# A change to a kernel

A Trainium2 kernel in raw Bass. Each change is traced through the code before it is run; then its result is given, and at the end why.

## The inputs

From the reference program:

~~~python
D_MODEL = 1024
BATCH = 1
SEQ = 256
DEPTH = 2
GRID_W = 64
CTX_LEN = 256
EPS = 1e-6
ROPE_THETA = 10000.0
Q_BLOCK = 128
FOURIER_WIDTH = D_MODEL // 4
FOURIER_GROUPS = 4
FOURIER_GROUP_DIM = FOURIER_WIDTH // FOURIER_GROUPS
DIFF_WIDTH = D_MODEL - FOURIER_WIDTH
DIFF_HEAD_DIM = 64
DIFF_V_DIM = 2 * DIFF_HEAD_DIM
DIFF_HEADS = DIFF_WIDTH // DIFF_V_DIM
IN_WIDTH_EVEN = 3 * DIFF_WIDTH + FOURIER_WIDTH
ATTN_SCALE = DIFF_HEAD_DIM ** -0.5
LAMBDA_STD = 0.1
CONV_WIDTH = 31
D_FF = -(-8 * D_MODEL // (3 * 256)) * 256
HEAD_DIM = 64
CONV_CH = 256
CONV_WIDTH_2 = 3
HGRN_HEADS = 4
HGRN_DK = 64
HGRN_DV = 64
HGRN_QK = HGRN_HEADS * HGRN_DK
HGRN_WIDTH = HGRN_HEADS * HGRN_DV
CHUNK = 64
FOX_HEADS = 8
FOX_WIDTH = FOX_HEADS * HEAD_DIM
MIX_WIDTH = CONV_CH + HGRN_WIDTH + FOX_WIDTH
MIX_IN_SIZES = (CONV_CH, CONV_CH, CONV_CH,
                HGRN_QK, HGRN_QK, HGRN_WIDTH, HGRN_WIDTH,
                FOX_WIDTH, FOX_WIDTH, FOX_WIDTH, FOX_HEADS)
D_FF_2 = 2816
def setup_inputs(seed=0):
    out = dict(first_inputs(seed))
    for name, value in second_inputs(seed + 1).items():
        if name != "x":
            out[name + "_2"] = value
    return out
def setup_inputs(seed=0):
    import zlib
    import numpy as np
    out = dict(_drawn_inputs(seed))
    spreads = {}
    factors = {'ev_lambda_q2': 8.0,
     'od_pw1_b': 6.774,
     'od_dw_b': 3.988,
     'od_ln_b': 5.133,
     'od_pw2_b': 3.319,
     'ffn1_norm_2': 3.728,
     'hgrn_out_gain_2': 7.802,
     'fox_q_gain_2': 8.0,
     'fox_k_gain_2': 8.0,
     'ffn2_norm_2': 5.632}
    for name, (base, spread) in spreads.items():
        noise = np.random.default_rng([zlib.crc32(name.encode()), seed]).standard_normal(out[name].shape)
        drawn = base * np.exp(spread * noise) if base else spread * noise
        out[name] = __import__('jax').numpy.asarray(drawn.astype(out[name].dtype))
    for name, factor in factors.items():
        out[name] = (out[name] * factor).astype(out[name].dtype)
    return out
~~~

## The kernel

This version passes the check below. Parts that the changes do not touch are left out, as marked.

~~~python
from contextlib import ExitStack
import numpy as np
import concourse.bass as bass
from concourse import mybir
F32 = mybir.dt.float32
F32R = mybir.dt.float32r
U8 = mybir.dt.uint8
ALU = mybir.AluOpType
ACT = mybir.ActivationFunctionType
AX = mybir.AxisListType
P = 128
D = 1024
KD = D // P
T = 2
S = T * P
# ... lines 16 to 18 left out
HALF = 256
CH = 2 * HALF
SLAB = 2048
RING = 4
# ... lines 23 to 25 left out
GRID_W, ROPE_THETA, HD = 64, 10000.0, 64
# ... lines 27 to 73 left out
    def up(self, name, key=0, step=1):
        assert (name, key) not in self.table, (name, key)
        shared = SEMAPHORE.get(name, name)
        self.n[shared] = self.n.get(shared, 0) + step
        self.table[name, key] = self.n[shared]
        return self.sem(name), step
    def at(self, name, key=0):
        return self.sem(name), 1 if self.known is None else self.known[name, key]
def row_tiles(w):
    return w.rearrange("(k p) n -> p k n", p=P)
def weight_slabs(A):
    slabs, first, dense = [], {}, []
# ... lines 86 to 94 left out
    def add(parts, split=True):
# ... lines 96 to 100 left out
    def up_slab(wa, ca, wb, cb, half):
        va, vb = row_tiles(wa), row_tiles(wb)
        ks = slice(4 * half, 4 * half + 4)
        def parts(slot):
            v = slot[:, :].rearrange("p (k n) -> p k n", k=4)
            return [(v[:, :, 0:HALF], va[:, ks, ca:ca + HALF]), (v[:, :, HALF:CH], vb[:, ks, cb:cb + HALF])]
# ... lines 107 to 113 left out
        first[name] = len(dense)
# ... lines 115 to 130 left out
        first[name] = len(dense)
# ... lines 132 to 198 left out
DOWNS = [(4, 0), (NC, 1), (4, 0), (NC, 1), (NC, None), (4, None), (NC, None), (NC, None), (4, None), (NC, None)]
SHIFTED = {0: (0, 2), 1: (1, 0), 2: (1, 2)}
# ... lines 201 to 203 left out
GAINS = {3: "ffn1_0", 4: "mix2_0", 5: "ffn2_0", 6: "ffn1_1", 7: "mix2_1", 8: "ffn2_1"}
# ... lines 205 to 213 left out
def program(nc, A, out, known):
    ctx = ExitStack()
    with ctx:
        counts = Counts(nc, ctx, known)
        up, at = counts.up, counts.at
# ... lines 219 to 231 left out
        XTh = place("XTh", [P, KD, S], F32R)
# ... lines 233 to 235 left out
        FULL = place("FULL", [P, KD, S])
# ... lines 237 to 243 left out
        COLS = place("COLS", [P, A["cols"].shape[1]])
        CS = place("CS", [P, KD, 32])
        MODS = place("MODS", [P, 2, 4, KD])
# ... lines 247 to 252 left out
        ST = place("ST", [P, 64])
# ... lines 254 to 261 left out
        bank = [ctx.enter_context(nc.psum_tensor(f"bank{b}", [P, 512], F32)) for b in range(8)]
        acc = [[bank[4 + 2 * t + n] for n in range(2)] for t in range(T)]
        tok = [slice(t * P, (t + 1) * P) for t in range(T)]
# ... lines 265 to 278 left out
        QT = tile_at("QT", [P, HEADS1, S], ht_at + 36864)
        ROPE = tile_at("ROPE", [P, T, 2, 32], ht_at + 43008)
        LQ = tile_at("LQ", [P, 4, HD], ht_at + 43520)
        KT = [tile_at(f"KT{i}", [P, 2, 2 * S], (gate_at + 4096, tmp_at + 12288, row_at)[i]) for i in range(3)]
        TURNED = [tile_at(f"turned{n}", [P, T, 4, 32], row_at + 1024 * n) for n in range(4)]
# ... lines 284 to 336 left out
        def col(name, n=KD):
            return COLS[:, vec[name]:vec[name] + n]
        slabs, first, dense = weight_slabs(A)
# ... lines 340 to 347 left out
        def turn_bank(p, t, h):
            return bank[6 + h] if p - 1 in MIXES and t else bank[2 + 2 * t + h]
        def two_first(p):
            return p in (0, 1, 2, 3)
        o_cx, o_cb, o_cc, o_hq, o_hf, o_hv, o_hg, o_fq, o_fk, o_fv = 0, 256, 512, 768, 1024, 1280, 1536, 1792, 2304, 2816
        def tensor_engine(pe):
# ... lines 354 to 361 left out
            def half_chunk(d, half, groups, signal=True, between=None):
                r = ready(d)
                for k in range(4):
                    if between is not None and k == 2:
                        between()
                    kk = 4 * half + k
                    wh, wl = hi[r][:, k * CH:(k + 1) * CH], lo[r][:, k * CH:(k + 1) * CH]
                    for b, h, l, t in groups:
                        last = three(b[:, :], h[:, kk, tok[t]], l[:, kk, tok[t]], wh, wl, kk == 0, kk == KD - 1)
# ... lines 371 to 396 left out
            def half_turn(l, mod, h, b):
                shifts = [u for u in ADA_HALVES if u[1] not in (2, 5)]
                i = shifts.index((l, mod, h))
                if i:
                    pl, pm, ph = shifts[i - 1]
                    pe.wait_ge(*at("mods", (pl, pm, ph, "full")))
# ... lines 403 to 417 left out
            def turn_half(mod, h):
                pe.wait_ge(*at("row", (0, mod, h)))
                for k in range(4):
                    kk = 4 * h + k
                    last = pe.matmul(bank[2 + mod][:, 2 * kk:2 * kk + 2], ROW[0:98, mod * CH + k * P:mod * CH + (k + 1) * P],
# ... lines 423 to 450 left out
            def diff_scores(u):
# ... lines 452 to 454 left out
                for c in range(2):
                    cs = slice(c * HD, (c + 1) * HD)
                    last = pe.matmul(bank[scored[u % 2][c]][:, :], QT[cs, h, tok[t]], KT[h // 2][cs, h % 2, :], start=True,
# ... lines 458 to 480 left out
            x_groups_in = [(bank[t], XTh, XTl, t) for t in range(T)]
# ... lines 482 to 493 left out
            half_chunk(d + 2, 0, [(bank[2 + t], XTh, XTl, t) for t in range(T)])
            half_chunk(d + 3, 1, [(bank[2 + t], XTh, XTl, t) for t in range(T)])
# ... lines 496 to 584 left out
            def fourier_rows(t):
                r = ready(first["down0"])
                for n in range(2):
                    kk = 2 * DOWN0[0] + n
                    sh, sl = XTh[:, kk, tok[t]], XTl[:, kk, tok[t]]
# ... lines 590 to 622 left out
            def normed_first(p):
                return p in SHIFTED or p == 3
            def turn(p, t):
                rows = XN if p in SHIFTED else X
                if p in SHIFTED:
# ... lines 628 to 632 left out
                for h in range(2):
                    b = turn_bank(p, t, h)
# ... lines 635 to 637 left out
                    last.then_inc(*up("turned", (p, t, h)))
            def down(p, xh, xl, late, order=None, before=None, after=None, head=None):
                nslab, d = DOWNS[p][0], first[f"down{p}"]
                order = order or range(nslab)
                def products(s, t):
                    r = (d + s) % RING
                    for n in range(2):
                        kk = 2 * order[s] + n
                        sh, sl = xh[:, kk, tok[t]], xl[:, kk, tok[t]]
                        w = [(hi[r][:, n * D + m * 512:n * D + m * 512 + 512], lo[r][:, n * D + m * 512:n * D + m * 512 + 512])
                             for m in range(2)]
                        begin, end = s == 0 and n == 0, s == nslab - 1 and n == 1
# ... lines 650 to 655 left out
                for s in range(1 if p == 0 else 0, nslab - 3):
# ... lines 657 to 670 left out
                for s in range(nslab - 3, nslab):
# ... lines 672 to 678 left out
                products(nslab - 3, 1).then_inc(*up("used", d + nslab - 3))
                if p < 9 and not normed_first(p):
                    turn(p, 0)
                products(nslab - 2, 1).then_inc(*up("used", d + nslab - 2))
                if normed_first(p):
                    turn(p, 0)
                products(nslab - 1, 1).then_inc(*up("used", d + nslab - 1))
            def columns_ready(p, t, half):
                pe.wait_ge(*at("xt_hi", (p, t, half)))
                pe.wait_ge(*at("xt_lo", (p, t, half)))
            def first_chunk(p):
                d = first[f"up{p}"]
                def products(half, t):
                    r = (d + half) % RING
                    for k in range(4):
                        kk = 4 * half + k
                        last = three(bank[t][:, :], XTh[:, kk, tok[t]], XTl[:, kk, tok[t]],
                                     hi[r][:, k * CH:(k + 1) * CH], lo[r][:, k * CH:(k + 1) * CH], kk == 0, kk == KD - 1)
# ... lines 697 to 708 left out
            def first_chunks(p, between, after):
                d = first[f"up{p}"]
                def products(c, half, t):
                    r = (d + 2 * c + half) % RING
                    for k in range(4):
                        if (c, t, k) == (1, 0, 2):
                            pe.wait_ge(*at("lo", d + 2 * c + half))
                        kk = 4 * half + k
                        last = three(bank[2 * c + t][:, :], XTh[:, kk, tok[t]], XTl[:, kk, tok[t]],
                                     hi[r][:, k * CH:(k + 1) * CH], lo[r][:, k * CH:(k + 1) * CH], kk == 0, kk == KD - 1)
# ... lines 719 to 740 left out
            def x_groups(c):
                return [(bank[2 * (c % 2) + t], XTh, XTl, t) for t in range(T)]
            def ffn(p):
# ... lines 744 to 765 left out
                for c in range(2 if normed_first(p) else 1, NC):
# ... lines 767 to 770 left out
                    if p in SHIFTED:
# ... lines 772 to 783 left out
                if p in SHIFTED:
                    pe.wait_ge(*at("gate_full", (*FFN_GATE[p], 1)))
                if p == 0:
                    pe.wait_ge(*at("mods", (1, 1, 0, "full")))
# ... lines 788 to 795 left out
            down(0, XTh, XTl, last_pair, DOWN0, before_w_out)
# ... lines 797 to 855 left out
            pe.wait_ge(*at("mods", (1, 4, 1, "full")))
            down(2, XTh, XTl, gate_here, before=before_pw2)
# ... lines 858 to 874 left out
            def hgrn_products(l, i, lhs, rhs, b):
                for h in range(HG_H):
                    for t in range(T):
                        part = slice((h % 2) * HD, (h % 2 + 1) * HD)
                        o = (2 * t + h // 2) * P
                        last = pe.matmul(bank[b + h % 2][:, o:o + P], lhs[part, h // 2, tok[t]],
                                         rhs[part, h // 2, tok[t]], start=True, stop=True)
                last.then_inc(*up("hg_prod", (l, i)))
            def hgrn_cross(l, b):
                for h in range(HG_H):
                    part = slice((h % 2) * HD, (h % 2 + 1) * HD)
                    o = h // 2 * P
                    last = pe.matmul(bank[b + h % 2][:, o:o + P], K1[part, h // 2, tok[0]], Q1[part, h // 2, tok[1]],
# ... lines 888 to 920 left out
            def fox_scores(l, i):
                b0 = 2 if i % 2 else 4
                places = [(t, (t + 1) * P, 0 if t else 2 * P) for t in (1, 0)]
                for t, n, o in places:
                    for x in range(2):
                        part = slice(64 * x, 64 * x + HD)
                        pe.matmul(bank[b0 + x][:, o:o + n], QKT[part, i, tok[t]], QKT[part, 4 + i, 0:n], start=(t == 1), stop=False)
# ... lines 928 to 930 left out
                for t, n, o in places:
                    for x in range(2):
                        rows, one = slice(64 * x, 64 * x + 64), 2 * i + x
                        last = pe.matmul(bank[b0 + x][:, o:o + n], SEL[rows, one:one + 1].broadcast_to([64, P]),
# ... lines 935 to 960 left out
            def mix(p):
# ... lines 962 to 964 left out
                for k in range(KD):
                    o = 32 * (k % 4)
                    last = pe.matmul(bank[7][o:o + 32, 0:S], WF[:, k, :], FULL[:, k, :], start=(k < 4), stop=(k >= 4),
                                     tile_position=(0, o))
                last.then_inc(*up("fox_parts", l))
                for s in range(2, 12):
# ... lines 971 to 977 left out
                    if s == 2:
                        pe.wait_ge(*at("masks"))
                        pe.wait_ge(*at("fox_zrow", l))
                        for t in range(T):
                            last = pe.matmul(bank[7][:, S + t * FOX_H:S + (t + 1) * FOX_H], SG[:, 0, tok[t]],
# ... lines 983 to 1016 left out
                def gate_columns(t):
                    for k in range(KD):
                        wh, wl = hi[r][:, k * HALF:(k + 1) * HALF], lo[r][:, k * HALF:(k + 1) * HALF]
                        last = three(bank[t][:, 0:HALF], XTh[:, k, tok[t]], XTl[:, k, tok[t]], wh, wl, k == 0, k == KD - 1)
# ... lines 1021 to 1030 left out
                def result(s, t, parts=(0, 1)):
# ... lines 1032 to 1034 left out
                    for n in parts:
                        kk = 2 * s + n
                        sh, sl = XTh[:, kk, tok[t]], XTl[:, kk, tok[t]]
# ... lines 1038 to 1085 left out
        def scalar_engine(act):
            def split(d):
                if d >= len(dense):
                    return
                g, r = dense[d], d % RING
                act.wait_ge(*at(f"landed{g % RAW}", (g, 1)))
                if d >= RING:
                    act.wait_ge(*at("used", d - RING))
                act.activation(hi[r][:, :], raw[g % RAW][:, :], ACT.Copy).then_inc(*up("hi", d))
# ... lines 1095 to 1098 left out
            def bias_rows(l, mod):
                act.dma_start(GATE[:, int(mod == 5), :],
                              A["ada_b"][l, mod * D:(mod + 1) * D].partition_broadcast(P)).then_inc(*up(f"bias{mod}", l, 16))
            def high(name, i, dst, src, made):
                act.wait_ge(*made)
                act.activation(dst, src, ACT.Copy).then_inc(*up(name, i))
# ... lines 1105 to 1110 left out
            act.activation(CS[:, :, 0:2], col("c", 2 * KD).rearrange("p (c k) -> p k c", c=2), ACT.Silu).then_inc(*up("cs"))
            junk = FULL[:, 0:4, :].rearrange("p k s -> p (k s)")
            def squares(n, src, loaded):
                act.wait_ge(*at(loaded))
                for t in range(T):
# ... lines 1116 to 1118 left out
                    act.activation(ST[:, o:o + 1], ST[:, o:o + 1], ACT.Sqrt, scale=1.0 / D,
                                   bias=col("eps", 1)).then_inc(*up("std_in", (n, t)))
# ... lines 1121 to 1127 left out
            for h in range(2):
# ... lines 1129 to 1134 left out
                for i in (2 * h, 2 * h + 1):
                    high("x_hi", i, XTh[:, 2 * i:2 * i + 2, :], FULL[:, 2 * i:2 * i + 2, :], at("x_full", 2 * i + 1))
# ... lines 1137 to 1157 left out
            def heads(n, b):
                i = (n - 3) // 2
                dst, scale = (QT[:, 2 * n:2 * n + 2, :], HD ** -0.5) if n < 3 else                     (KT[i][:, :, S:2 * S], 1.0) if n % 2 else (KT[i][:, :, 0:S], 1.0)
                act.wait_ge(*at("heads_turned", n))
                act.activation(dst, b[:, :].rearrange("p (h s) -> p h s", h=2), ACT.Copy,
                               scale=scale).then_inc(*up("heads_act", n))
# ... lines 1164 to 1166 left out
            for i in range(4):
                high("c_hi", i, CTXh[:, 2 * i:2 * i + 2, :], FULL[:, 2 * i:2 * i + 2, :], at("c_full", 2 * i + 1))
# ... lines 1169 to 1201 left out
            def diff_softmax(u):
# ... lines 1203 to 1207 left out
                for c, pb in ((0, P0[j]), (1, P1[j])):
                    act.activation(pb[:, :], bank[scored[j][c]][:, :], ACT.Exp, bias=st[:, c:c + 1],
# ... lines 1210 to 1224 left out
            def pair_norm(i, n):
                ss = SS[:, :, 2 * i:2 * i + 2 * n]
                act.wait_ge(*at("diff_sq", 4 * (i + n) - 1))
                act.activation(ss, ss, ACT.Sqrt, scale=1.0 / VD, bias=col("eps", 1)).then_inc(*up("diff_std", i))
# ... lines 1229 to 1236 left out
            def o_high(i):
                k = 2 * (i % 2)
                high("o_hi", i, XTh[:, 2 * i:2 * i + 2, :], OT[:, k:k + 2, :], at("o_full", i))
# ... lines 1240 to 1259 left out
            split(d + 12)
            o_high(1)
            split(d + 13)
            o_high(2)
            loaded_for = []
            def table(func, key):
                if loaded_for:
                    act.wait_ge(*at("table", loaded_for[-1]))
                act.activation(TABLE[:, :], col("eps", 1), func).then_inc(*up("table", key))
                loaded_for.append(key)
            def rows(p, t):
                if p != 3 and p not in SHIFTED:
                    return
                st = ST[:, 2 + t:3 + t] if p == 3 else ST[:, t:t + 1]
                act.wait_ge(*at("added", (p, t)))
                act.activation(XN[:, t, :], X[:, t, :], ACT.Square, accum_out=st).then_inc(*up("sq", (p, t)))
                act.wait_ge(*at("sq", (p, t)))
                act.activation(st, st, ACT.Sqrt, scale=1.0 / D, bias=col("eps", 1)).then_inc(*up("std", (p, t)))
            def turn(p, t):
# ... lines 1279 to 1292 stand in the diff
                if p < 9:
                    table(ACT.Sqrt, (p, "sqrt"))
                for s in range(nslab - 3):
                    if late is not None and s == 0:
                        late()
                    split(d + s + RING)
                    if after:
                        after(s)
                rows(p, 0)
                if two_first(p):
                    split(d + nslab - 3 + RING)
                if p < 9:
                    turn(p, 0)
                if not two_first(p):
                    split(d + nslab - 3 + RING)
                split(d + nslab - 2 + RING)
                if two_first(p):
                    split(d + nslab - 1 + RING)
                rows(p, 1)
            def first_chunk(p):
                d = first[f"up{p}"]
                turn(p, 1)
                if not two_first(p):
                    split(d - 1 + RING)
                if p not in SHIFTED:
# ... lines 1318 to 1321 left out
                    act.activation(ST[:, 0:T], ST[:, 0:T], ACT.Sqrt, scale=1.0 / D, bias=col("eps", 1)).then_inc(*up("std2", p))
# ... lines 1323 to 1325 left out
            def ffn(p):
# ... lines 1327 to 1331 left out
                for c in range(NC):
                    if c == 0:
                        first_chunk(p)
                        if p not in SHIFTED:
# ... lines 1336 to 1347 left out
                    for t in range(T):
                        act.activation(SG[:, t, :], bank[2 * (c % 2) + t][:, 0:HALF], ACT.Silu,
                                       scale=1.0 if p in SHIFTED else ST[:, t:t + 1]).then_inc(*up("gated_ffn", (f, c, t)))
# ... lines 1351 to 1386 left out
            junk2 = FULL[:, 0:4, :].rearrange("p k s -> p (k s)")
            for t in range(T):
# ... lines 1389 to 1391 left out
                act.activation(junk2, CV[:, t, :], ACT.Square, bias=LN[:, t, 5:6],
                               accum_out=LN[:, t, 6:7]).then_inc(*up("ln_sq", t))
                act.wait_ge(*at("ln_sq", t))
                act.activation(LN[:, t, 7:8], LN[:, t, 6:7], ACT.Sqrt, scale=1.0 / D,
                               bias=col("eps", 1)).then_inc(*up("ln_std", t))
            table(ACT.Silu, "ln_silu")
            for i in range(4):
                act.wait_ge(*at("ln_turned", i))
                for k in (2 * i, 2 * i + 1):
                    last = act.activation(FULL[:, k, :], bank[i][:, (k % 2) * S:(k % 2 + 1) * S], ACT.Silu,
                                          scale=col("od_ln_g")[:, k:k + 1], bias=col("od_ln_b")[:, k:k + 1])
                last.then_inc(*up("ln_silu", i))
                high("ln_hi", i, XTh[:, 2 * i:2 * i + 2, :], FULL[:, 2 * i:2 * i + 2, :], at("ln_silu", i))
# ... lines 1405 to 1410 left out
            def fox_key(l, i, b):
                act.wait_ge(*at("fox_turned", (l, 2 + i)))
                act.activation(QKT[:, 4 + 2 * i:6 + 2 * i, :], bank[b][:, :].rearrange("p (k s) -> p k s", k=2),
                               ACT.Identity, scale=col(f"foxk{l}", 1)).then_inc(*up("fox_k", (l, i)))
# ... lines 1415 to 1420 left out
            def fox_softmax(l, i):
                b0 = 2 if i % 2 else 4
                act.wait_ge(*at("fox_low", (l, i)))
                for x in range(2):
                    if i >= 2:
                        act.wait_ge(*at("fox_pturned", (l, i - 2, x)))
                    for t in (1, 0):
                        n, o = (t + 1) * P, 0 if t else 2 * P
                        last = act.activation(FP[i % 2][x][:, o:o + n], bank[b0 + x][:, o:o + n], ACT.Exp,
                                              bias=fox_stat(i, 3 * x + (0 if t else 2), 1), accum_out=fox_stat(i, 6 + 2 * x + t, 1))
# ... lines 1431 to 1436 left out
            def fox_values(l, i):
# ... lines 1438 to 1441 left out
                for t in range(T):
                    last = act.activation(YR[:, t, HALF + 2 * i * HD:HALF + (2 * i + 1) * HD],
                                          bank[6][:, 3 * P + t * HD:3 * P + (t + 1) * HD], ACT.Identity,
                                          scale=fox_stat(i, 6 + t, 1))
                last.then_inc(*up("fox_oa", (l, i)))
            def mix(p):
                l, d = MIXES[p], first[f"up{p}"]
                def rows_of(c):
                    act.wait_ge(*at("used", d + 2 * c + 1))
                    act.activation(mix_columns(0, c), bank[2 * (c % 2)][:, :].rearrange("p (x n) -> p x n", x=2),
                                   ACT.Identity, scale=ST[:, 0:1]).then_inc(*up("um_act", (l, c)))
# ... lines 1453 to 1462 left out
                act.activation(K2[:, :, :], PZ[:, :, :], ACT.Sigmoid, scale=-1.0).then_inc(*up("hg_sig", l))
                split(d + 6)
                act.wait_ge(*at("fox_abs", l))
                act.activation(FZ[:, 3, :, :], FZ[:, 2, :, :], ACT.Exp, scale=-1.0).then_inc(*up("fox_e", l))
                act.wait_ge(*at("hg_abs", l))
                act.activation(PM[:, :, :], PX[:, :, :], ACT.Exp, scale=0.5)
                act.activation(PN[:, :, :], PA[:, :, :], ACT.Exp, scale=-1.0)
                act.wait_ge(*at("hg_sig", l))
                act.activation(PZ[:, :, :], PB[:, :, :], ACT.Exp, scale=-1.0).then_inc(*up("hg_e", l))
# ... lines 1472 to 1479 left out
                act.activation(NCT[:, :], bank[7][:, 0:S], ACT.Copy, scale=-1.0).then_inc(*up("fox_high", l))
# ... lines 1481 to 1517 left out
                for t in range(T):
                    last = act.activation(GS[:, t, :], bank[t][:, 0:HALF], ACT.Silu, scale=ST[:, t:t + 1])
                last.then_inc(*up("hg_silu", l))
                table(ACT.Exp, (l, "fox_exp"))
                high("y_hi", (l, 0), XTh[:, 0:2, :], CBT[:, :, :], at("c3_out", l))
# ... lines 1523 to 1536 left out
                high("y_hi", (l, 1), XTh[:, 2:4, :], bank[4][:, :].rearrange("p (k s) -> p k s", k=2), at("y_turned", (l, 1)))
# ... lines 1538 to 1542 left out
                high("y_hi", (l, 2), XTh[:, 4:6, :], bank[2][:, :].rearrange("p (k s) -> p k s", k=2), at("y_turned", (l, 2)))
                split(d + 16)
                fox_values(l, 3)
                high("y_hi", (l, 3), XTh[:, 6:8, :], bank[3][:, :].rearrange("p (k s) -> p k s", k=2), at("y_turned", (l, 3)))
# ... lines 1547 to 1551 left out
        def vector_engine(dve):
            def split(d):
                if d >= len(dense):
                    return
                g, r = dense[d], d % RING
                dve.wait_ge(*at(f"landed{g % RAW}", (g, 1)))
                if d >= RING:
                    dve.wait_ge(*at("used", d - RING))
                dve.wait_ge(*at("hi", d))
                dve.tensor_tensor(lo[r][:, :], raw[g % RAW][:, :], hi[r][:, :].bitcast(F32), ALU.subtract).then_inc(*up("lo", d))
            def split_first(d):
                g, r = dense[d], d % RING
                dve.wait_ge(*at(f"landed{g % RAW}", (g, 1)))
                dve.wait_ge(*at("used", d - RING))
                dve.wait_ge(*at("hi", d))
                dve.tensor_tensor(lo[r][:, 0:SLAB // 2], raw[g % RAW][:, 0:SLAB // 2], hi[r][:, 0:SLAB // 2].bitcast(F32),
                                  ALU.subtract).then_inc(*up("lo_first", d))
# ... lines 1569 to 1572 left out
            def ada_mods(l, mod, b):
# ... lines 1574 to 1576 left out
                bias = COLS[:, o:o + KD]
                dve.wait_ge(*at("ada_turned", (l, mod)))
                dve.tensor_tensor(MODS[:, l, n, :], sums[:, :, 0], bias, ALU.add).then_inc(*up("mods", (l, n, 0)))
                if n % 2:
                    gain = col(f"mix{l}" if n == 1 else f"ffn{l}")
                    dve.wait_ge(*at("mods", (l, n, 0)))
                    dve.scalar_tensor_tensor(out=MODS[:, l, n, :], in0=MODS[:, l, n, :], scalar=1.0, in1=gain, op0=ALU.add,
                                             op1=ALU.mult).then_inc(*up("mods", (l, n, 1)))
            def ada_quarter(l, mod, s):
# ... lines 1586 to 1598 left out
                for k in range(4):
                    kk = 4 * (s % 2) + k
                    if kk == 0:
                        m = dve.tensor_scalar(part, w[:, k, :], CS[:, kk, 0:1], None, ALU.mult)
                    else:
                        dve.wait_ge(*at("ada_part", (l, mod, h, kk - 1)))
                        m = dve.scalar_tensor_tensor(out=part, in0=w[:, k, :], scalar=CS[:, kk, 0:1], in1=part, op0=ALU.mult,
                                                     op1=ALU.add)
                    m.then_inc(*up("ada_part", (l, mod, h, kk)))
            def half_mods(l, mod, h, b):
                n, ks = (0, 1, None, 2, 3)[mod], slice(4 * h, 4 * h + 4)
                sums = b[:, 0:2 * KD].rearrange("p (k c) -> p k c", c=2)
                o = vec[f"ada_b{l}"] + mod * KD
                bias = COLS[:, o + 4 * h:o + 4 * h + 4]
                dve.wait_ge(*at("ada_turned", (l, mod, h)))
                if n % 2 == 0:
                    dve.tensor_tensor(MODS[:, l, n, ks], sums[:, ks, 0], bias, ALU.add).then_inc(*up("mods", (l, mod, h, "full")))
                    return
                gain = col(f"mix{l}" if n == 1 else f"ffn{l}")
                dve.tensor_tensor(MODS[:, l, n, ks], sums[:, ks, 0], bias, ALU.add).then_inc(*up("mods", (l, mod, h, "sum")))
                dve.wait_ge(*at("mods", (l, mod, h, "sum")))
                dve.scalar_tensor_tensor(out=MODS[:, l, n, ks], in0=MODS[:, l, n, ks], scalar=1.0, in1=gain[:, ks], op0=ALU.add,
                                         op1=ALU.mult).then_inc(*up("mods", (l, mod, h, "full")))
            def half_gate(l, mod, h, b):
                part = GATE[:, int(mod == 5), h * 512:(h + 1) * 512]
                dve.wait_ge(*at(f"bias{mod}", l))
                dve.wait_ge(*at("gate_sum", (l, mod, h)))
                dve.tensor_tensor(part, b[:, :], part, ALU.add).then_inc(*up("gate_full", (l, mod, h)))
            def first_mods(mod, h):
                name, ks, b = ("first", "second")[h], slice(4 * h, 4 * h + 4), bank[2 + mod]
                sums = b[:, 0:2 * KD].rearrange("p (k c) -> p k c", c=2)
                o = vec["ada_b0"] + mod * KD
                bias = COLS[:, o + 4 * h:o + 4 * h + 4]
                dve.wait_ge(*at("ada_turned", (0, mod, h)))
                dve.tensor_tensor(MODC[:, mod, ks], sums[:, ks, 1], bias, ALU.add).then_inc(*up("modc", (mod, name)))
                dve.tensor_tensor(MODS[:, 0, mod, ks], sums[:, ks, 0], bias, ALU.add).then_inc(*up("mods", (0, mod, name, 0)))
                if mod == 1:
                    dve.wait_ge(*at("mods", (0, mod, name, 0)))
                    dve.scalar_tensor_tensor(out=MODS[:, 0, mod, ks], in0=MODS[:, 0, mod, ks], scalar=1.0, in1=col("mix0")[:, ks],
                                             op0=ALU.add, op1=ALU.mult).then_inc(*up("mods", (0, mod, name, 1)))
            def context_mods():
                dve.wait_ge(*at("modc", (1, "second")))
                dve.scalar_tensor_tensor(out=MODC[:, 1, :], in0=MODC[:, 1, :], scalar=1.0, in1=col("mix0"), op0=ALU.add,
                                         op1=ALU.mult).then_inc(*up("modc", (1, 1)))
            def low(name, i, dst, src, h, made):
                dve.wait_ge(*made)
                dve.tensor_tensor(dst, src, h.bitcast(F32), ALU.subtract).then_inc(*up(name, i))
            def columns_of(name, banks, pairs, gains, shifts, h, l, k0=0, key=lambda i: i, between=None):
                for i in pairs:
                    b = bank[banks[i % len(banks)]]
                    dve.wait_ge(*at(f"{name}_turned", key(i)))
                    for k in (2 * i, 2 * i + 1):
                        src = b[:, (k % 2) * S:(k % 2 + 1) * S]
                        if shifts is not None:
                            m = dve.tensor_scalar(FULL[:, k, :], src, gains[:, k:k + 1], shifts[:, k:k + 1], ALU.mult, ALU.add)
                        else:
                            m = dve.tensor_copy(FULL[:, k, :], src)
# ... lines 1656 to 1658 left out
                    ks = slice(k0 + 2 * i, k0 + 2 * i + 2)
                    low(f"{name}_lo", key(i), l[:, ks, :], FULL[:, 2 * i:2 * i + 2, :], h[:, ks, :], at(f"{name}_hi", key(i)))
# ... lines 1661 to 1669 left out
            for h in range(2):
# ... lines 1671 to 1675 left out
                columns_of("x", (4, 5, 6, 7), (2 * h, 2 * h + 1), MODS[:, 0, 1, :], MODS[:, 0, 0, :], XTh, XTl,
# ... lines 1677 to 1696 left out
            def rotate(c, cc):
                part = UROW[:, :, cc:cc + HALF].rearrange("p t (h x d) -> p t h x d", h=4, x=2)
                x1, x2 = part[:, :, :, 0, :], part[:, :, :, 1, :]
                cos = ROPE[:, :, 0:1, :].broadcast_to([P, T, 4, 32])
                sin = ROPE[:, :, 1:2, :].broadcast_to([P, T, 4, 32])
# ... lines 1702 to 1720 left out
            def bound_differences():
                l0, l1 = col("lb0", 2), col("lb1", 2)
# ... lines 1723 to 1745 left out
            def factor():
# ... lines 1747 to 1750 left out
                dve.tensor_scalar(SUBG[:, 0:1], col("subln", 1), 1.0 - LAMBDA_INIT, None, ALU.mult).then_inc(*up("subg"))
# ... lines 1752 to 1823 left out
            def pair_norm(i, made):
                ss = SS[:, :, 2 * i:2 * i + 2]
                dve.wait_ge(*at("diff_rstd", made))
                ov = OROW[:, :, 2 * i * P:(2 * i + 2) * P].rearrange("p t (h d) -> p t h d", h=2)
                dve.tensor_tensor(ov, ov, ss.unsqueeze(3).broadcast_to([P, T, 2, VD]), ALU.mult).then_inc(*up("diff_normed", i))
# ... lines 1829 to 1834 left out
            def o_low(i):
                k = 2 * (i % 2)
                ks = slice(2 * i, 2 * i + 2)
                low("o_lo", i, XTl[:, ks, :], OT[:, k:k + 2, :], XTh[:, ks, :], at("o_hi", i))
# ... lines 1839 to 1869 left out
            def residual(p, t):
                gate = DOWNS[p][1]
                if gate is not None and t == 0:
                    dve.wait_ge(*at("gate_full", (((0, 2), (0, 5), (1, 2), (1, 5))[p] + (1,))))
                if p == 2 and t == 0:
                    dve.wait_ge(*at("down_bias", 1))
                if t == 0:
                    dve.wait_ge(*at("summed", p))
                else:
                    dve.wait_ge(*at("used", first[f"down{p}"] + DOWNS[p][0] - 1))
                for n in range(2):
                    cols = slice(n * 512, n * 512 + 512)
                    src = sums_of(p)[t][n][:, :]
                    if gate is None:
                        half = 0.5 if DOWNS[p][0] == NC else 1.0
                        last = dve.scalar_tensor_tensor(out=X[:, t, cols], in0=src, scalar=half, in1=X[:, t, cols],
                                                        op0=ALU.mult, op1=ALU.add)
                    else:
                        last = dve.tensor_tensor(XN[:, t, cols], src, GATE[:, gate, cols], ALU.mult)
                if gate is not None:
                    last.then_inc(*up("down_gated", (p, t)))
                    dve.wait_ge(*at("down_gated", (p, t)))
# ... lines 1892 to 1900 stand in the diff
                if p != 3 and p not in SHIFTED:
                    return
                st = ST[:, 2 + t:3 + t] if p == 3 else ST[:, t:t + 1]
                dve.wait_ge(*at("std", (p, t)))
                dve.reciprocal(st, st).then_inc(*up("rstd", (p, t)))
                dve.wait_ge(*at("rstd", (p, t)))
                if p == 3:
                    dve.scalar_tensor_tensor(out=X[:, t, :], in0=X[:, t, :], scalar=st, in1=GATE[:, 0, :], op0=ALU.mult,
                                             op1=ALU.mult).then_inc(*up("final", t))
# ... lines 1910 to 1928 stand in the diff
                    low("xt_lo", (p, t, h), XTl[:, ks, tok[t]], FULL[:, ks, tok[t]], XTh[:, ks, tok[t]],
                        at("xt_hi", (p, t, h)))
            def down(p, late, after=None):
                nslab, d = DOWNS[p][0], first[f"down{p}"]
                for s in range(nslab - 3):
                    if late is not None and s == 0:
                        late()
                    split(d + s + RING)
# ... lines 1937 to 1949 stand in the diff
                    split(d + nslab - 3 + RING)
                    rows(p, 1)
            def first_chunk(p):
                d = first[f"up{p}"]
                turn(p, 1)
                if not two_first(p):
                    split(d - 2 + RING)
                    split(d - 1 + RING)
                if p not in SHIFTED:
                    dve.wait_ge(*at("std2", p))
                    dve.reciprocal(ST[:, 0:T], ST[:, 0:T]).then_inc(*up("rstd2", p))
                split(d + RING)
            def ffn(p, during=None):
                f, d = FFNS[p], first[f"up{p}"]
                def turn_chunk(c, b):
                    src = b[:, :].rearrange("p (k s) -> p k s", k=2)
                    low("ht_lo", (f, c), HTl[:, 2 * c:2 * c + 2, :], src, HTh[:, 2 * c:2 * c + 2, :], at("ht_hi", (f, c)))
                def ffn_mods(c):
                    gates, shifts = halves_of(FFN_ADA[p][c - 2])
# ... lines 1969 to 1972 left out
                for c in range(NC):
                    if c == 0:
                        first_chunk(p)
                        if p not in SHIFTED:
                            dve.wait_ge(*at("rstd2", p))
                    else:
                        split(d + 2 * c + RING)
                        turn_chunk(c - 1, bank[4])
                        if p in SHIFTED and c >= 2:
                            ffn_mods(c)
                    for t in range(T):
                        b = bank[2 * (c % 2) + t]
                        dve.wait_ge(*at("gated_ffn", (f, c, t)))
                        if p in SHIFTED:
# ... lines 1987 to 1992 left out
                    if p in SHIFTED:
# ... lines 1994 to 2007 left out
            def multiply(c):
                cos, sin = (bank[4 + n][0:FREQ, :].rearrange("p (o n) -> p o n", o=T) for n in range(2))
                wc, ws = (WH[0:FREQ, n, c * HALF:(c + 1) * HALF].unsqueeze(1).broadcast_to([FREQ, T, HALF]) for n in range(2))
# ... lines 2011 to 2063 left out
            for i in range(4):
                low("ln_lo", i, XTl[:, 2 * i:2 * i + 2, :], FULL[:, 2 * i:2 * i + 2, :], XTh[:, 2 * i:2 * i + 2, :],
# ... lines 2066 to 2098 left out
            def select(l, i, level, b):
                dve.wait_ge(*at("hg_prod", (l, i)))
                for t in range(T):
# ... lines 2102 to 2105 left out
                    mask = MASKS[:, level, :].unsqueeze(1).broadcast_to([P, HG_H, P])
                    dve.copy_predicated(HA[:, t, :, :], mask, bank[b + t][:, :].rearrange(
                        "p (h s) -> p h s", h=HG_H)).then_inc(*up("hg_sel", (l, i, t)))
            def fox_query(l, i, b):
                dve.wait_ge(*at("fox_turned", (l, i)))
                dve.tensor_scalar(QKT[:, 2 * i:2 * i + 2, :], bank[b][:, :].rearrange("p (k s) -> p k s", k=2),
                                  col(f"foxq{l}", 1), HD ** -0.5, ALU.mult, ALU.mult).then_inc(*up("fox_q", (l, i)))
# ... lines 2113 to 2130 left out
            def fox_values(l, i):
# ... lines 2132 to 2136 left out
                dve.tensor_tensor(YR[:, :, c:c + HD], bank[7][:, 3 * P:4 * P].rearrange("p (t d) -> p t d", t=T),
                                  fox_stat(i, 8, 2).unsqueeze(2).broadcast_to([P, T, HD]), ALU.mult).then_inc(*up("fox_ob", (l, i)))
# ... lines 2139 to 2155 left out
            def hgrn_heads(l, step):
# ... lines 2157 to 2165 left out
                elif step == 1:
                    dve.wait_ge(*at("hg_silu", l))
                    dve.wait_ge(*at("small2", (l, 2)))
                    dve.tensor_tensor(gsh, gsh, OG[:, :].unsqueeze(1).broadcast_to([P, 8, HD]), ALU.mult).then_inc(*up("hg_og", l))
                else:
# ... lines 2171 to 2173 left out
                    dve.tensor_tensor(heads, heads, st.unsqueeze(2).broadcast_to([P, 8, HD]), ALU.mult).then_inc(*up("hg_normed", l))
                    dve.wait_ge(*at("hg_normed", l))
                    dve.tensor_tensor(YR[:, :, 0:HALF], K1[:, :, :], GS[:, :, :], ALU.mult).then_inc(*up("hg_gated", l))
            def mix(p):
# ... lines 2178 to 2220 left out
                least, ln = (FZ[:, n, :, :].unsqueeze(2).broadcast_to([P, T, P // FOX_H, FOX_H]) for n in (1, 3))
# ... lines 2222 to 2267 left out
                for t in range(T):
                    v = qk[:, t, :].rearrange("p (h d) -> p h d", d=HD)
                    dve.tensor_tensor(v, v, FST[:, t, :].unsqueeze(2).broadcast_to([P, 16, HD]),
# ... lines 2271 to 2294 left out
                low("y_lo", (l, 0), XTl[:, 0:2, :], CBT[:, :, :], XTh[:, 0:2, :], at("y_hi", (l, 0)))
# ... lines 2296 to 2306 left out
                low("y_lo", (l, 1), XTl[:, 2:4, :], bank[4][:, :].rearrange("p (k s) -> p k s", k=2), XTh[:, 2:4, :],
# ... lines 2308 to 2314 left out
                low("y_lo", (l, 2), XTl[:, 4:6, :], bank[2][:, :].rearrange("p (k s) -> p k s", k=2), XTh[:, 4:6, :],
# ... lines 2316 to 2318 left out
                low("y_lo", (l, 3), XTl[:, 6:8, :], bank[3][:, :].rearrange("p (k s) -> p k s", k=2), XTh[:, 6:8, :],
# ... lines 2320 to 2325 left out
        def gpsimd_engine(pool):
# ... lines 2327 to 2347 left out
            for l in range(2):
# ... lines 2349 to 2367 left out
                for lv in range(1, len(LEVELS)):
# ... lines 2369 to 2371 left out
                    anchor = b2[:, :, n - 1:n].broadcast_to([P, 2 * S // (2 * n), n])
# ... lines 2373 to 2377 left out
                    if lv == 2:
                        bc = blk(BC, 64)
                        pool.tensor_tensor(blk(TN, 64), bc[:, :, 63:64].broadcast_to([P, 8, 64]), bc,
                                           ALU.subtract).then_inc(*up("hg_tail", l))
        def sync_engine(sp):
# ... lines 2383 to 2397 left out
            for t in range(T):
                sp.wait_ge(*at("added", (9, t)))
                sp.dma_start(out[0, tok[t], :], X[:, t, :]).then_inc(*up("stored", t, 16))
# ... lines 2401 to 2407 left out
def constants():
# ... lines 2409 to 2439 left out
    scale = 1.0 / np.sqrt(S * HD)
    ccm = np.zeros((P, 2, P), np.float32)
    for g in range(2):
        ccm[g * HD:(g + 1) * HD, 0, g * HD:(g + 1) * HD] = np.cos(ang) * scale
        ccm[g * HD:(g + 1) * HD, 1, g * HD:(g + 1) * HD] = -np.sin(ang) * scale
# ... lines 2445 to 2466 left out
def columns(inputs):
# ... lines 2468 to 2486 left out
    add("eps", np.full(P, EPS, np.float32))
    for l in range(2):
        add(f"ada_b{l}", inputs["ada_b"][l])
    bias = np.asarray(inputs["od_dw_b"])[0].reshape(1, 4, 1, HALF)
    return {"cols": np.ascontiguousarray(np.concatenate(parts).T),
            "conv_bias": np.ascontiguousarray(np.broadcast_to(bias, (1, 4, T, HALF)))}, vec
# ... lines 2493 to 2510 left out
~~~

## The check

Each version is built for the chip and then run in the instruction-level simulator with its race detector on. The run must end, and the outputs must be finite and agree with the reference within bounds. A version can fail by a data race, a semaphore race, a deadlock, NaN or inf, wrong values, a read of memory that it has not written, or a refusal by the build. The simulator fills memory that was never written with NaN and refuses most reads of bytes that still belong to an earlier tile.

## Change 1, to the kernel above

~~~diff
--- before.py
+++ after.py
@@ -1279,14 +1279,18 @@
                 if p in SHIFTED:
                     l, n = SHIFTED[p]
                     act.wait_ge(*at("mods", ((0, 4), (1, 1, 1, "full"), (1, 4, 1, "full"))[p] if p else (0, 3, 1)))
-                    act.wait_ge(*at("turned", (p, t, 0)))
-                    for kk in range(4):
-                        last = act.activation(FULL[:, kk, tok[t]], turn_bank(p, t, 0)[:, kk * P:(kk + 1) * P], ACT.Identity,
-                                              scale=MODS[:, l, n + 1, kk:kk + 1], bias=MODS[:, l, n, kk:kk + 1])
-                    last.then_inc(*up("full_act", (p, t)))
                 for h in range(2):
                     ks = slice(4 * h, 4 * h + 4)
-                    made = at("full_act", (p, t)) if p in SHIFTED and h == 0 else at("full", (p, t, h))
+                    if p not in SHIFTED:
+                        made = at("full", (p, t, h))
+                    else:
+                        act.wait_ge(*at("turned", (p, t, h)))
+                        for kk in range(4 * h, 4 * h + 4):
+                            last = act.activation(FULL[:, kk, tok[t]], turn_bank(p, t, h)[:, (kk % 4) * P:(kk % 4 + 1) * P],
+                                                  ACT.Identity, scale=MODS[:, l, n + 1, kk:kk + 1],
+                                                  bias=MODS[:, l, n, kk:kk + 1])
+                        last.then_inc(*up("full_act", (p, t, h)))
+                        made = at("full_act", (p, t, h))
                     high("xt_hi", (p, t, h), XTh[:, ks, tok[t]], FULL[:, ks, tok[t]], made)
             def down(p, late, after=None):
                 nslab, d = DOWNS[p][0], first[f"down{p}"]
@@ -1892,9 +1896,11 @@
                     last = dve.tensor_tensor(X[:, t, :], X[:, t, :], XN[:, t, :], ALU.add)
                 last.then_inc(*up("added", (p, t)))
             def rows(p, t):
-                if t == 1 and two_first(p):
+                if t == 1 and p == 3:
                     split_first(first[f"up{p}"] - 2 + RING)
                 residual(p, t)
+                if t == 1 and p in SHIFTED:
+                    split_first(first[f"up{p}"] - 2 + RING)
                 if t == 1 and two_first(p):
                     split_second(first[f"up{p}"] - 2 + RING)
                     split_first(first[f"up{p}"] - 1 + RING)
@@ -1910,19 +1916,12 @@
                 else:
                     dve.tensor_scalar(XN[:, t, :], X[:, t, :], st, None, ALU.mult).then_inc(*up("normed", (p, t)))
             def turn(p, t):
-                for h in range(1 if p in SHIFTED else 0, 2):
+                for h in range(2) if p not in SHIFTED else ():
                     b = turn_bank(p, t, h)
                     ks = slice(4 * h, 4 * h + 4)
                     dve.wait_ge(*at("turned", (p, t, h)))
-                    if p in SHIFTED:
-                        l, n = SHIFTED[p]
-                        for k in range(4):
-                            kk = 4 * h + k
-                            last = dve.tensor_scalar(FULL[:, kk, tok[t]], b[:, k * P:(k + 1) * P], MODS[:, l, n + 1, kk:kk + 1],
-                                                     MODS[:, l, n, kk:kk + 1], ALU.mult, ALU.add)
-                    else:
-                        last = dve.tensor_tensor(FULL[:, ks, tok[t]], b[:, :].rearrange("p (k s) -> p k s", k=4),
-                                                 col(GAINS[p])[:, ks].unsqueeze(2).broadcast_to([P, 4, P]), ALU.mult)
+                    last = dve.tensor_tensor(FULL[:, ks, tok[t]], b[:, :].rearrange("p (k s) -> p k s", k=4),
+                                             col(GAINS[p])[:, ks].unsqueeze(2).broadcast_to([P, 4, P]), ALU.mult)
                     last.then_inc(*up("full", (p, t, h)))
                 for h in range(2):
                     ks = slice(4 * h, 4 * h + 4)
@@ -1937,13 +1936,16 @@
                     if after:
                         after(s)
                 rows(p, 0)
+                if p in SHIFTED:
+                    split(d + nslab - 3 + RING)
                 if p < 9:
                     turn(p, 0)
                 if p - 1 in MIXES:
                     rows(p, 1)
                     split(d + nslab - 3 + RING)
                 elif two_first(p):
-                    split(d + nslab - 3 + RING)
+                    if p not in SHIFTED:
+                        split(d + nslab - 3 + RING)
                     rows(p, 1)
                     split_second(d + nslab - 1 + RING)
                 else:
~~~

### Trace

1. The hunks in order.
- ACT `turn`: for p in `SHIFTED` (0, 1, 2), ACT now makes both halves of `FULL[:, kk, tok[t]]` from `turn_bank(p, t, h)`. The key of `full_act` grows from (p,t) to (p,t,h).
- DVE `rows`: for p in 0..2, `split_first(U-2+RING)` moves from before `residual(p, 1)` to after it, with U = `first["up{p}"]`. For p = 3 it stays.
- DVE `turn`: the write of FULL for h = 1 goes for p in `SHIFTED`. The `xt_lo` loop stays.
- DVE `down`: for p in `SHIFTED`, `split(d + nslab - 3 + RING)` moves ahead of `turn(p, 0)`.

2. Indices of the new activations. For h = 0, kk runs 0..3 and reads columns 0, 128, 256, 384 of `turn_bank(p,t,0)`. For h = 1, kk runs 4..7 and `kk % 4` gives 0..3, the same columns of the second bank. The removed DVE code read `b[:, k * P:(k + 1) * P]` for `kk = 4 * h + k`, so the mapping agrees. Scale is `MODS[:, l, n + 1, kk:kk + 1]` and bias `MODS[:, l, n, kk:kk + 1]`, the same multiply then add. PSUM in, SBUF out, fp32, with [P,1] operands: the Trainium skill's ScalarE page takes scale and bias as per-partition pointers, so the form is legal.

3. Does ACT read the upper half of MODS too early? The wait is (0,3,1), (1,1,1,"full") or (1,4,1,"full").
- For p = 0, `ada_mods` writes the whole KD-wide scale row, so for the scale the lower half already needed the same instructions; the shift row comes in halves from `half_mods`, earlier on DVE.
- For p = 1 and 2, `half_mods` writes `ks = slice(4*h, 4*h+4)`. The awaited key is half 1 of the scale, exactly MODS[n+1, 4:8].
- The shift's half 1, key (1,0,1) or (1,3,1), must come earlier on DVE. The counter `mods` then covers it. `ADA_HALVES` is left out, but `half_turn` chains each half behind the previous one, and the awaited keys end their pairs if the list goes by mod, then half. Nothing printed contradicts that order.

4. Does PE deliver both `turned` increments without needing ACT between them? PE `turn` runs `for h in range(2)` and increments (p,t,h). Inputs are XN rows made by DVE `normed`. ACT issues four activations for h = 0, `xt_hi` h = 0, then waits on h = 1. The lines before the loop are left out, but the old code made ACT and DVE wait for the same two increments, and ACT's first half is never a condition that PE lacks.

5. FULL, upper half: is a former reader still ordered before the new ACT writer? ACT waits `turned`, PE's turn consumes `normed`, and DVE issues that after its earlier uses of FULL, such as `ln_lo` for p = 2 and `xt_lo` of p - 1. VectorE is strict FIFO by the skill's PSUM page, and the lower half travels the same chain. The consuming `low("xt_lo", ...)` waits `xt_hi` (p,t,h), which ACT emits only after `act.wait_ge` on `full_act` (p,t,h). So DVE reads FULL after it has been written, and the loss of DVE's own `full` increment leaves no printed waiter: `made` uses `full` only where p is not in `SHIFTED`.

6. Removed wait: DVE no longer waits `turned` for h = 1. It still waits `xt_hi` (p,t,1), and ACT reached that only after `turned` (p,t,1). Later DVE writes to XN therefore remain behind PE's reads.

7. PSUM. For t = 0 the turn banks are 2 and 3; for t = 1, 4 and 5 (no p in 0..2 follows a mix, as the mixes are p = 4 and 7 by the `GAINS` names). Banks 4 and 5 are `acc[0]`, read by `residual(p, 0)` before `normed` (p,0), hence before turn(p,1). Next writers are PE in `first_chunks`, into `bank[2*c + t]`; bank 2 is for c = 1, t = 0, bank 3 for c = 1, t = 1. The products take XTh and XTl columns, guarded by `columns_ready`, whose waits on `xt_hi` put the ACT reads first. Bank 3 formerly had a DVE reader and now has an ACT reader; ACT now reads banks 2 and 3 serially, so no cross-engine read pair arises.

8. Moved `split(d + nslab - 3 + RING)`: can it block? It needs `hi` of that slab, which ACT issues in `if two_first(p): split(d + nslab - 3 + RING)`, before ACT's `turn(p, 0)`. It needs `used` of d+nslab-3, incremented by `products(nslab - 3, 1)`, which PE issues before its `turn(p, 0)`. For p = 0, nslab = 4: the slab is d+5, `used` is d+1. With p = 1 nslab is NC and the relation is identical. Nothing on that path wants `xt_lo`. No cycle.

9. Moved `split_first` in `rows(p, 1)`. `residual(p, 1)` waits `used` of d+nslab-1, from PE's `products(nslab - 1, 1)`, which follows PE's `turn(p, 0)`; that needs only `normed` (p,0), already issued by DVE. After residual, DVE waits `hi` of U-2+RING and U-1+RING. ACT issues both after `turn(p, 0)` and before its `rows(p, 1)`, which waits `added`. ACT's turn(p,0) needs PE only. So ACT reaches both splits, DVE gets them, and then `std` (p,1) comes from ACT. A landed slab needs an older raw slot freed: that of a split slab by its older splits, which DVE has issued in the same order, that of an `ada` slab by its earlier use on PE or DVE. Closed by ACT's order, splits first and `rows(p, 1)` last.

10. Does PE hang waiting for a delayed slab? `first_chunks` waits `lo_first` or `lo` of slabs up to U+3 for t = 0. DVE finishes U+3 with `split_second(d + nslab - 1 + RING)`, after `rows(p, 1)`, which depends on `used` (signalled earlier by PE) and `std` (ACT). PE is not needed again before turn(p,1). DVE `first_chunk` enters `turn(p, 1)` only afterwards.

11. Semaphore counts. The order of `lo` stays nslab-3, nslab-2, nslab-1, with `lo_first` before each of the last two, exactly as before. U = d + nslab makes U-2 the slab nslab-2. Each slab is split once: in the two-first branch the guard `if p not in SHIFTED` prevents a second `up`. For p = 3 the guard is true and `p == 3` keeps its `split_first`. For p >= 4, `two_first` is false and both paths are unchanged. `full_act` has four ups per p, all from ACT, with distinct keys, so the assertion in `up` holds.

12. Slots: `lo[r]` writes keep `used`, `landed` and `hi` waits in `split` and `split_first`; `split_second` is unseen but still directly follows its first half in order.

13. Weighing. No printed line yields a cycle, a missing order, a wrong column or a doubled key. The riskiest new access is ACT's write of FULL[:, 4:8] and its read of the upper MODS; the first is closed by `act.wait_ge(*at("turned", (p, t, h)))` with DVE's wait on `xt_hi`, the second by the wait on the half-1 scale key, given the unseen order of `ADA_HALVES`. A pass is the forecast.

Verdict before the run: it passes the check (chance of passing: 86 in 100).

### Result

The version passed the check. It also gave the right result on a Trainium2 chip.

## Why change 1 passed

A near version failed with a data race:

~~~text
PsumBankConflict: PSUM bank conflict (core 0): Activation READ(bank2) and the earlier DVE READ(bank2) both use PSUM bank 2, partitions 0-31, and nothing orders them: the earlier instruction is DVE instruction #256 and engine Activation is only synchronized with DVE instructions through #252.
[cut]
~~~

From that version to this one (the hunks that bear on the fault; 3 others are left out):

~~~diff
--- before.py
+++ after.py
@@ -1282,13 +1282,15 @@
                 for h in range(2):
                     ks = slice(4 * h, 4 * h + 4)
-                    if p in SHIFTED:
+                    if p not in SHIFTED:
+                        made = at("full", (p, t, h))
+                    else:
                         act.wait_ge(*at("turned", (p, t, h)))
                         for kk in range(4 * h, 4 * h + 4):
-                            last = act.activation(XTh[:, kk, tok[t]], turn_bank(p, t, h)[:, (kk % 4) * P:(kk % 4 + 1) * P],
+                            last = act.activation(FULL[:, kk, tok[t]], turn_bank(p, t, h)[:, (kk % 4) * P:(kk % 4 + 1) * P],
                                                   ACT.Identity, scale=MODS[:, l, n + 1, kk:kk + 1],
                                                   bias=MODS[:, l, n, kk:kk + 1])
-                        last.then_inc(*up("xt_hi", (p, t, h)))
-                    else:
-                        high("xt_hi", (p, t, h), XTh[:, ks, tok[t]], FULL[:, ks, tok[t]], at("full", (p, t, h)))
+                        last.then_inc(*up("full_act", (p, t, h)))
+                        made = at("full_act", (p, t, h))
+                    high("xt_hi", (p, t, h), XTh[:, ks, tok[t]], FULL[:, ks, tok[t]], made)
             def down(p, late, after=None):
                 nslab, d = DOWNS[p][0], first[f"down{p}"]
@@ -1913,17 +1917,10 @@
                     dve.tensor_scalar(XN[:, t, :], X[:, t, :], st, None, ALU.mult).then_inc(*up("normed", (p, t)))
             def turn(p, t):
-                for h in range(2):
+                for h in range(2) if p not in SHIFTED else ():
                     b = turn_bank(p, t, h)
                     ks = slice(4 * h, 4 * h + 4)
                     dve.wait_ge(*at("turned", (p, t, h)))
-                    if p in SHIFTED:
-                        l, n = SHIFTED[p]
-                        for k in range(4):
-                            kk = 4 * h + k
-                            last = dve.tensor_scalar(FULL[:, kk, tok[t]], b[:, k * P:(k + 1) * P], MODS[:, l, n + 1, kk:kk + 1],
-                                                     MODS[:, l, n, kk:kk + 1], ALU.mult, ALU.add)
-                    else:
-                        last = dve.tensor_tensor(FULL[:, ks, tok[t]], b[:, :].rearrange("p (k s) -> p k s", k=4),
-                                                 col(GAINS[p])[:, ks].unsqueeze(2).broadcast_to([P, 4, P]), ALU.mult)
+                    last = dve.tensor_tensor(FULL[:, ks, tok[t]], b[:, :].rearrange("p (k s) -> p k s", k=4),
+                                             col(GAINS[p])[:, ks].unsqueeze(2).broadcast_to([P, 4, P]), ALU.mult)
                     last.then_inc(*up("full", (p, t, h)))
                 for h in range(2):
~~~

The easiest place to break was the turn banks for p in `SHIFTED`. The deciding rule is on the Trainium skill's PSUM page, and the message enforces it: two engines may not touch one bank and quadrant at once, reads against reads included.

In the near version DVE's `turn` ran `for h in range(2)` and read `b[:, k * P:(k + 1) * P]`. ACT read `turn_bank(p, t, h)` as well, straight into XTh. Both reads followed the same `turned` (p, t, h), and no wait printed ordered one read behind the other. Bank 2 is `turn_bank(p, 0, 0)`, so the message's pair is likely DVE's `tensor_scalar` and ACT's `activation` there.

In the passing version DVE's loop is `for h in range(2) if p not in SHIFTED else ()`. ACT alone reads the banks and writes FULL, and `high` makes XTh from it after `full_act`. DVE's `xt_lo` takes FULL from SBUF behind `xt_hi`.

The kernel before the change was protected by splitting the banks: ACT took h = 0, and DVE started at `1 if p in SHIFTED else 0`.

The trace in hindsight. The forecast was right. Step 7 decided it: with DVE's h = 1 read gone, ACT reads banks 2 and 3 serially, and "no cross-engine read pair arises". Step 5 adds that DVE now gets its data from FULL behind `xt_hi`.

Two details of the trace were false, though neither touched the outcome. Step 9 says that ACT's `turn(p, 0)` needs PE only, but it also waits on `mods`, which DVE makes. Step 12 says that `split_second` directly follows its first half, but for U-1+RING the `reciprocal` and `tensor_scalar` of `rows(p, 1)` stand between the two.

Step 3 rested on the left-out order of `ADA_HALVES`, step 7 on the unprinted body of `sums_of` and the left-out part of `first_chunks`, step 10 on partly left-out waits, and step 12 on the unseen `split_second`. The pass settles for this run that the upper half of MODS is ready in time and that the moved splits do not deadlock.

To carry over. When work on a PSUM bank moves from VectorE to ScalarE, check that the old engine's read of that bank is removed or ordered by a semaphore, since two reads waiting on the same producer still conflict.
